# A change to a kernel

A Trainium2 kernel in raw Bass. Each change is traced through the code before it is run; then its result is given, and at the end why.

## The inputs

From the reference program:

~~~python
D_MODEL = 1024
BATCH = 1
SEQ = 256
DEPTH = 2
GRID_W = 64
CTX_LEN = 256
N_MIXERS = 2
N_ATTN_LAYERS = (DEPTH + 1) // 2
N_POOL_LAYERS = DEPTH // 2
N_MOD = 6
N_HEADS = 8
HEAD_DIM = 64
V_DIM = 2 * HEAD_DIM
ROPE_THETA = 10000.0
Q_BLOCK = 128
POOL_WINDOWS = (2, 4, 8, 16)
N_POOL_GROUPS = 4
POOL_GROUP_DIM = D_MODEL // N_POOL_GROUPS
N_EXPERTS = 32
N_EXPERT_GROUPS = 4
EXPERTS_PER_GROUP = N_EXPERTS // N_EXPERT_GROUPS
TOP_K = 2
D_EXPERT = D_MODEL // 2
MOE_BLOCK = 256
NORM_EPS = 1e-6
kernel_name = 'hybrid_diffattn_pool_moe_dit'
_drawn_inputs = setup_inputs
def setup_inputs(seed: int = 0) -> dict:
    key = jax.random.key(seed)
    ks = jax.random.split(key, 26)
    f32 = jnp.float32
    D = D_MODEL
    G = POOL_GROUP_DIM
    def nrm(k, shape, scale):
        return jax.random.normal(k, shape, f32) * scale
    return {
        'x': nrm(ks[0], (BATCH, SEQ, D), 1.0),
        'c': nrm(ks[1], (BATCH, D), 1.0),
        'ctx': nrm(ks[2], (BATCH, CTX_LEN, D), 1.0),
        'c_ctx': nrm(ks[3], (D,), 1.0),
        'ada_w': nrm(ks[4], (DEPTH, D, N_MOD * D), 0.5 * D ** -0.5),
        'ada_b': nrm(ks[5], (DEPTH, N_MOD * D), 0.01),
        'norm1_g': 1.0 + nrm(ks[6], (DEPTH, D), 0.05),
        'norm2_g': 1.0 + nrm(ks[7], (DEPTH, D), 0.05),
        'attn_w_in': nrm(ks[8], (N_ATTN_LAYERS, D, 3 * D), D ** -0.5),
        'attn_w_out': nrm(ks[9], (N_ATTN_LAYERS, N_HEADS * V_DIM, D), (N_HEADS * V_DIM) ** -0.5),
        'attn_q_gain': 1.0 + nrm(ks[10], (N_ATTN_LAYERS, HEAD_DIM), 0.05),
        'attn_k_gain': 1.0 + nrm(ks[11], (N_ATTN_LAYERS, HEAD_DIM), 0.05),
        'attn_lq1': nrm(ks[12], (N_ATTN_LAYERS, HEAD_DIM), 0.1),
        'attn_lk1': nrm(ks[13], (N_ATTN_LAYERS, HEAD_DIM), 0.1),
        'attn_lq2': nrm(ks[14], (N_ATTN_LAYERS, HEAD_DIM), 0.1),
        'attn_lk2': nrm(ks[15], (N_ATTN_LAYERS, HEAD_DIM), 0.1),
        'attn_sub_gain': 1.0 + nrm(ks[16], (N_ATTN_LAYERS, V_DIM), 0.05),
        'pool_w_in': nrm(ks[17], (N_POOL_LAYERS, D, D), D ** -0.5),
        'pool_w_group': nrm(ks[18], (N_POOL_LAYERS, N_POOL_GROUPS, G, G), G ** -0.5),
        'pool_scale': 1.0 + nrm(ks[19], (N_POOL_LAYERS, D), 0.1),
        'pool_w_out': nrm(ks[20], (N_POOL_LAYERS, D, D), D ** -0.5),
        'router_w': nrm(ks[21], (D, N_EXPERTS), D ** -0.5),
        'router_b': nrm(ks[22], (N_EXPERTS,), 0.01),
        'moe_w_gate': nrm(ks[23], (DEPTH, N_EXPERTS, D, D_EXPERT), D ** -0.5),
        'moe_w_up': nrm(ks[24], (DEPTH, N_EXPERTS, D, D_EXPERT), D ** -0.5),
        'moe_w_down': nrm(ks[25], (DEPTH, N_EXPERTS, D_EXPERT, D), D_EXPERT ** -0.5),
    }
def setup_inputs(seed=0):
    import zlib
    import numpy as np
    out = dict(_drawn_inputs(seed))
    spreads = {}
    factors = {'attn_q_gain': 5.665, 'attn_lq2': 8.0, 'router_b': 3.139}
    for name, (base, spread) in spreads.items():
        noise = np.random.default_rng([zlib.crc32(name.encode()), seed]).standard_normal(out[name].shape)
        drawn = base * np.exp(spread * noise) if base else spread * noise
        out[name] = jnp.asarray(drawn.astype(out[name].dtype))
    for name, factor in factors.items():
        out[name] = (out[name] * factor).astype(out[name].dtype)
    return out
~~~

## The kernel

This version passes the check below. Parts that the changes do not touch are left out, as marked.

~~~python
import math
from contextlib import ExitStack
import numpy as np
import concourse.bass as bass
from concourse import mybir
F32 = mybir.dt.float32
BF16 = mybir.dt.bfloat16
I32 = mybir.dt.int32
ALU = mybir.AluOpType
ACT = mybir.ActivationFunctionType
AX = mybir.AxisListType.X
P = 128
D = 1024
KC = D // P
SEQ = 256
NT = SEQ // P
HEADS, HD = 8, 64
EPS = 1e-6
LAM_INIT = 0.8 - 0.6 * math.exp(-0.3 * 0)
SCALE = HD ** -0.5
NE, NG, PER_G = 32, 4, 8
# ... lines 22 to 43 stand in the diff
N_VEC = V_ADA + 64
R_QG, R_KG, R_LQ, R_RB = 0, 64, 128, 384
N_ROW = 416
# ... lines 47 to 53 left out
def constants():
    c = np.zeros((P, N_CONST_D), np.float32)
    r = np.arange(P)
    c[:, C_ID:C_ID + P] = np.eye(P)
# ... lines 58 to 70 stand in the diff
    t = np.arange(SEQ)
    ar = (t // 64).astype(np.float32)[:, None] * inv
    ac = (t % 64).astype(np.float32)[:, None] * inv
# ... lines 74 to 79 left out
def program(nc, x_d, ctx_d, ada_w, ada_b, w_in, w_out, pool_in, pool_grp, pool_out, router_w,
            w_gate, w_up, w_down, vec_d, row_d, const_d, rope_d, inv_n_d, out_d):
    stack = ExitStack()
    with stack:
        def sb(name, n, dt=F32):
            return stack.enter_context(nc.sbuf_tensor(name, [P, n], dt))
        def sem(name):
# ... lines 87 to 95 stand in the diff
        rope_g = sb("rope_g", 4 * 2 * HD)
        ccols = sb("ccols", KC * 32)
# ... lines 98 to 100 left out
        ov_info = sb("ov_info", 8, I32)
        PS = stack.enter_context(nc.psum_tensor("PS", [P, 8, 512], F32))
        def bank(i, n=1):
            return PS[:, i, :] if n == 1 else PS[:, i:i + n, :].rearrange("p b n -> p (b n)")
        ident = const[:, C_ID:C_ID + P]
# ... lines 106 to 112 left out
        work = 28672
# ... lines 114 to 120 left out
        xn0 = ring[:, work + 5120:work + 7168].rearrange("p (t d) -> p t d", t=NT)
        rope_raw = ring[:, work + 7168:work + 7424].rearrange("p (a t d) -> p a t d", a=2, t=NT)
# ... lines 123 to 128 stand in the diff
        wmix = ring[:, work + 3072:work + 4096].rearrange("p (b n) -> p b n", b=2)
        wT = ring[:, work + 4096:work + 5120].rearrange("p (b c n) -> p b c n", b=2, c=4)
# ... lines 131 to 139 stand in the diff
        slot = [ring[:, 12288 * i:12288 * (i + 1)] for i in range(3)]
# ... lines 141 to 162 stand in the diff
        def t2(ap):
            return ap.rearrange("p (t e) -> p t e", t=NT)
# ... lines 165 to 174 left out
        ssn, msn = stat[:, 12:14], stat[:, 14:16]
# ... lines 176 to 183 left out
        def col(l, what):
            c = 32 * l + 8 * what
            return cols[:, c:c + 8]
# ... lines 187 to 191 left out
        rw_in, bias0_in, bias1_in = sem("rw_in"), sem("bias0_in"), sem("bias1_in")
        unit_in = [[sem(f"unit_in_{u}_{half}") for half in range(2)] for u in range(3)]
        w_in_s = {n: sem(f"w{n}_in") for n in "vqo"}
        chain = sem("chain")
        zeroed, minus_half, silu_c, lam_sum, lam_exp = (sem(n) for n in ("zeroed", "minus_half", "silu_c", "lam_sum", "lam_exp"))
        ss_ready, ms_ready, pow_done, xn0_ready = (sem(n) for n in ("ss_ready", "ms_ready", "pow_done", "xn0_ready"))
        mod_mm, mod_raw, mod_fin, mod_used, ada_acc = (sem(n) for n in ("mod_mm", "mod_raw", "mod_fin", "mod_used", "ada_acc"))
        xt_x, xt_c, h_x, h_c = (sem(n) for n in ("xt_x", "xt_c", "h_x", "h_c"))
        proj_done, proj_used, sq_ready, qn_ready, kq_tr, kq_in = (sem(n) for n in ("proj_done", "proj_used", "sq_ready", "qn_ready", "kq_tr", "kq_in"))
        scored, max_ready, exp_done, w_ready, w_tr, wT_ready, pv_done, o_ready, on_ready, o_tr, oT_ready = (
            sem(n) for n in ("scored", "max_ready", "exp_done", "w_ready", "w_tr", "wT_ready", "pv_done", "o_ready", "on_ready", "o_tr", "oT_ready"))
        op_done, x_upd, ssn_ready, xn_ready, nt_tr, h2_v, h2_a = (sem(n) for n in ("op_done", "x_upd", "ssn_ready", "xn_ready", "nt_tr", "h2_v", "h2_a"))
        rt_part, rt_sb, rt_logit, lg_ready, lg_exp, rt_sel, rt_cnt, routed = (sem(n) for n in ("rt_part", "rt_sb", "rt_logit", "lg_ready", "lg_exp", "rt_sel", "rt_cnt", "routed"))
        pin_in, pout_in, invn_in, u_done, up_ready, d_ready, y1_done, y1_ready, po_done = (
            sem(n) for n in ("pin_in", "pout_in", "invn_in", "u_done", "up_ready", "d_ready", "y1_done", "y1_ready", "po_done"))
        diag_in, spread_in, spread_mm = sem("diag_in"), sem("spread_in"), sem("spread_mm")
        out_stored, borders = sem("out_stored"), sem("borders")
        class Layer:
            def __init__(self, l):
                self.l = l
                self.gu_in = [sem(f"gu_in{l}_{i}") for i in range(3)]
# ... lines 213 to 223 stand in the diff
        ov_slot = [L.slot(NE - 1) for L in layers]
        block = stack.enter_context(nc.Block())
        @block.sync
        def _(sp):
            def rows_of(w, c0, n):
                return w.rearrange("(k p) n -> p k n", p=P)[:, :, c0:c0 + n]
            def load_expert(L, e, s, freed=False):
                for part in range(2):
                    if freed:
                        sp.wait_ge((L.gu_half, L.gu_done)[part], e - 2)
                    for a, w in enumerate((w_gate, w_up)):
                        sp.dma_start(gu_w[s][:, a, 4 * part:4 * part + 4, :],
                                     w[L.l, e].rearrange("(p k) f -> p k f", p=P)[:, 4 * part:4 * part + 4, :]
                                     ).then_inc((L.gu_in, L.gu2_in)[part][s], 16)
# ... lines 238 to 289 left out
            for L in layers:
# ... lines 291 to 306 left out
                n_ov = sp.value_load(ov_info[0:1, OVER:OVER + 1], min_val=0, max_val=OVER)
# ... lines 308 to 316 left out
                if L.l == 0:
# ... lines 318 to 320 left out
                    sp.dma_start(TMP[:, 0:1024], inv_n_d[0].partition_broadcast(P)).then_inc(invn_in, 16)
# ... lines 322 to 326 left out
        def _(pool):
            nc.gpsimd.memset(mhalf[:, :], -0.5).then_inc(minus_half, 1)
            pool.wait_ge(minus_half, 1)
            def inverse_root(n, ap):
                pool.wait_ge(ms_ready, n + 1)
                nc.gpsimd.tensor_tensor(ap, ap, mhalf[:, 0:ap.shape[1]], ALU.pow).then_inc(pow_done, 1)
            inverse_root(0, ms0[:, 0:2])
            inverse_root(1, ms0[:, 2:4])
            for n in range(6):
# ... lines 336 to 343 stand in the diff
            def ada_mm(i, u):
                if i == 0:
# ... lines 346 to 348 left out
                for half in range(2):
                    pe.wait_ge(unit_in[u][half], 16 * UNIT_LOADS[u].index(i) + 16)
# ... lines 351 to 501 left out
            def norm_transpose(n):
                pe.wait_ge(xn_ready, 2 * n + 2)
                for k in range(KC):
                    if k >= 4:
                        pe.wait_ge((h2_v, h2_a)[k % 2], 4 * n + (k - 4) // 2 + 1)
                    for t in range(NT):
                        ins = tr(PS[:, 4 + k % 4, P * t:P * t + P], xn[:, t, P * k:P * k + P], ident)
                    ins.then_inc(nt_tr, 1)
# ... lines 510 to 516 stand in the diff
                                 start=c == 0, stop=c == 1)
                ins.then_inc(rt_part, 1)
# ... lines 519 to 524 left out
                chosen = t2(rt(8))
# ... lines 526 to 529 left out
                mm(PS[:, 2, 64:96], ones, chosen[:, 1, :], start=False, stop=True).then_inc(rt_cnt, 1)
            def accumulate_zero(start, done=None):
                z = ccols[:, :].bitcast(BF16)
                for b in range(4):
# ... lines 534 to 555 stand in the diff
            def down(s):
                for c in range(4):
# ... lines 558 to 563 left out
            def combine():
                for t in range(NT):
                    for f in range(2):
# ... lines 567 to 615 stand in the diff
                step(BODY * TURNS, 0, TURNS)
                step(BODY * TURNS + 1, 1, TURNS, last=True)
                n_ov = pe.value_load(ov_info[0:1, OVER:OVER + 1], min_val=0, max_val=OVER)
                s = ov_slot[L.l]
# ... lines 620 to 639 stand in the diff
            route_products(layers[0])
            experts(layers[0])
# ... lines 642 to 672 left out
        def _(act):
            A = nc.scalar.activation
# ... lines 675 to 712 left out
            def kq_copy(m):
                act.wait_ge(kq_tr, m + 1)
                src = bank(2, 2).rearrange("p (h t) -> p h t", h=HEADS)
# ... lines 716 to 720 left out
            def exponentials(u):
# ... lines 722 to 725 left out
                for m in range(2):
                    ins = A(probs[:, b, m, :], bank(4 + 2 * b + m), ACT.Exp, bias=ust(b, 2 + m),
                            scale=SCALE, accum_out=ust(b, 4 + m))
                ins.then_inc(exp_done, 1)
            def outputs(g):
                act.wait_ge(o_tr, g + 1)
                A(oT[:, 4 * (g % 2):4 * (g % 2) + 4, P * (g // 2):P * (g // 2) + P],
                  bank((2, 2, 0, 1)[g]).rearrange("p (j n) -> p j n", j=4), ACT.Identity,
                  scale=vec[:, V_SUB:V_SUB + 1]).then_inc(oT_ready, 1)
            for n in range(10):
# ... lines 736 to 738 left out
                src = bank(4 + 2 * (n % 2), 2)
# ... lines 740 to 761 left out
            for u in range(16):
# ... lines 763 to 771 left out
                    output_copy(u - 1)
                if u in (6, 10, 14):
# ... lines 774 to 781 stand in the diff
                for t in range(NT):
                    act.wait_ge(x_upd, 4 * n + 2 * t + 2)
                    if n or t:
                        act.wait_ge(ssn_ready, 2 * n + t)
                    A(bank(0, 2), x_sb[:, t, :], ACT.Square, accum_out=ssn[:, t:t + 1]).then_inc(ssn_ready, 1)
                for k in range(1, KC, 2):
                    act.wait_ge(nt_tr, 8 * n + k + 1)
                    A(h2T[:, k, :], PS[:, 4 + k % 4, 0:256], ACT.Identity, bias=col(l, what + 1)[:, k:k + 1],
                      scale=col(l, what)[:, k:k + 1]).then_inc(h2_a, 1)
            def route_part(L):
                act.wait_ge(rt_part, L.l + 1)
# ... lines 793 to 852 stand in the diff
                if b < 2:
                    act.wait_ge(borders, 1)
                else:
                    act.wait_ge(d_ready, b // 2)
                nc.scalar.copy(up[:, b % 2, PAD:PAD + SEQ], PS[:, 4 + b % 4, 0:256]).then_inc(up_ready, 1)
            for q in range(8):
                act.wait_ge(y1_done, q + 1)
                A(y1T[:, q, :], PS[:, 4 + q % 4, 0:256], ACT.Identity, scale=vec[:, V_PS + q:V_PS + q + 1]).then_inc(y1_ready, 1)
# ... lines 861 to 863 left out
            for q in range(4):
                t, half = q // 2, slice(512 * (q % 2), 512 * (q % 2) + 512)
                act.wait_ge(x_upd, 12 + q + 1)
                act.dma_start(out_d[0, P * t:P * t + P, half], x_sb[:, t, half]).then_inc(out_stored, 16)
            act.wait_ge(out_stored, 64)
        @block.vector
        def _(dve):
            V = nc.vector
            linked = [0]
            def link(ins):
                linked[0] += 1
                ins.then_inc(chain, 1)
                dve.wait_ge(chain, linked[0])
# ... lines 877 to 891 left out
            for a, r in ((0, R_QG), (2, R_KG)):
# ... lines 893 to 895 left out
                for t in range(NT):
                    to = tab[:, a + 1, t].rearrange("p (q h n) -> p q h n", q=2, h=2)
# ... lines 898 to 905 left out
            def mod_use(i):
# ... lines 907 to 915 left out
                parts = bank(0, 2).rearrange("p (k j m) -> p k j m", k=KC, j=4)
# ... lines 917 to 1064 left out
            def residual(g, first, wait):
                for q in range(4):
# ... lines 1067 to 1069 left out
                    half = slice(512 * (q % 2), 512 * (q % 2) + 512)
                    link(V.tensor_tensor(res_t, bank(first + q), gate_row[g][:, half], ALU.mult))
                    xs = x_sb[:, q // 2, half]
                    V.tensor_tensor(xs, xs, res_t, ALU.add).then_inc(x_upd, 1)
            def norm_part(n, l, what):
                for t in range(NT):
                    dve.wait_ge(ssn_ready, 2 * n + t + 1)
                    dve.wait_ge(x_upd, 4 * n + 2 * t + 2)
                    V.tensor_scalar(msn[:, t:t + 1], ssn[:, t:t + 1], 1.0 / D, EPS, ALU.mult, ALU.add).then_inc(ms_ready, 1)
# ... lines 1079 to 1085 left out
                for k in range(0, KC, 2):
                    dve.wait_ge(nt_tr, 8 * n + k + 1)
                    V.tensor_scalar(h2T[:, k, :], PS[:, 4 + k % 4, 0:256], col(l, what)[:, k:k + 1],
                                    col(l, what + 1)[:, k:k + 1], ALU.mult, ALU.add).then_inc(h2_v, 1)
            def across(ap, n=NE):
                return ap.unsqueeze(2).broadcast_to([P, NT, n])
            def row(c, n, m=NT):
# ... lines 1093 to 1105 stand in the diff
                link(V.reduce_max(mx, pr, AX))
                V.tensor_tensor(pr, pr, across(mx), ALU.subtract).then_inc(lg_ready, 1)
# ... lines 1108 to 1142 left out
                V.tensor_tensor(chosen, oh1, oh2, ALU.add).then_inc(rt_sel, 1)
                link(V.tensor_tensor(v12, v1, v2, ALU.add))
                link(V.reciprocal(v12, v12))
                V.tensor_tensor(gate[:, 0:2], v1, v12, ALU.mult)
# ... lines 1147 to 1155 stand in the diff
                link(V.tensor_tensor_scan(cum, const[:, C_ONES:C_ONES + 32], ov, 0.0, ALU.mult, ALU.add))
                link(V.tensor_tensor(before, cum, ov, ALU.subtract))
# ... lines 1158 to 1161 left out
                    ins = V.tensor_tensor(oh, pd, oh, ALU.mult)
                link(ins)
# ... lines 1164 to 1207 stand in the diff
                        hidden(e + 2)
                with dve.Fori(0, TURNS) as it:
                    for c in range(BODY):
                        step(BODY * it + c, c, it)
# ... lines 1212 to 1226 stand in the diff
                            lower_outputs(0).then_inc(L.ov_dve, 1)
            residual(0, 4, lambda q: dve.wait_ge(op_done, q + 1))
# ... lines 1229 to 1232 left out
            residual(1, 0, lambda q: dve.wait_ge(layers[0].acc_done, q + 1))
# ... lines 1234 to 1255 left out
def kernel(**inputs):
# ... lines 1257 to 1264 left out
    row = np.concatenate([a[n].reshape(-1) for n in ("attn_q_gain", "attn_k_gain", "attn_lq1", "attn_lk1", "attn_lq2",
                                                     "attn_lk2", "router_b")])[None]
    const, rope, inv_n = constants()
# ... lines 1268 to 1275 left out
~~~

## The check

Each version is built for the chip and then run in the instruction-level simulator with its race detector on. The run must end, and the outputs must be finite and agree with the reference within bounds. A version can fail by a data race, a semaphore race, a deadlock, NaN or inf, wrong values, a read of memory that it has not written, or a refusal by the build. The simulator fills memory that was never written with NaN and refuses most reads of bytes that still belong to an earlier tile.

## Change 1, to the kernel above

~~~diff
--- before.py
+++ after.py
@@ -22,22 +22,20 @@
 FF = 512
 SLOTS = 64
 OVER = (2 * SEQ) // (SLOTS + 1)
-GRP = 3
-BODY = 2 * GRP
+PAIR = 2 * SLOTS
+BODY = 6
 TURNS = NE // BODY
-GW = GRP * SLOTS
+HALF = SEQ
 WINDOWS = (2, 4, 8, 16)
 PAD = max(WINDOWS) // 2
 UP = SEQ + 2 * PAD
 C_ID, C_TRI, C_ONES, C_SEL = 0, 128, 256, 384
 C_IOTA = 512
-C_STACK = C_IOTA + GW
+C_STACK = C_IOTA + HALF
 C_W4 = C_STACK + 32
 C_W32 = C_W4 + 4
-C_BASE = C_W32 + 32
-C_DELTA = C_BASE + 32
-C_TILE = C_DELTA + 32
-N_CONST = C_TILE + 8
+C_DELTA = C_W32 + 32
+N_CONST = C_DELTA + 32
 C_DIAG = N_CONST
 N_CONST_D = C_DIAG + 16
 V_C, V_N1, V_N2, V_PS, V_SUB, V_ADA = 0, 16, 32, 48, 56, 57
@@ -58,13 +56,11 @@
     c[:, C_TRI:C_TRI + P] = r[:, None] < r[None, :]
     c[:, C_ONES:C_ONES + P] = 1
     c[::32, C_SEL:C_SEL + P] = 1
-    c[:, C_IOTA:C_IOTA + GW] = np.arange(GW)
+    c[:, C_IOTA:C_IOTA + HALF] = np.arange(HALF)
     c[:, C_STACK:C_STACK + 32] = r[:, None] % 32 == np.arange(32)
     c[:, C_W4:C_W4 + 4] = NG - np.arange(4)
     c[:, C_W32:C_W32 + 32] = NE - np.arange(32)
-    c[:, C_BASE:C_BASE + 32] = SLOTS * np.arange(32)
     c[:, C_DELTA:C_DELTA + 32] = NE * SLOTS - SLOTS - SLOTS * np.arange(32)
-    c[:, C_TILE:C_TILE + 8] = np.arange(8)
     c[:, C_DIAG:C_DIAG + 16] = r[:, None] % 16 == np.arange(16)
     half = HD // 2
     inv = (10000.0 ** (-np.arange(0, half, 2, dtype=np.float32) / half)).astype(np.float32)
@@ -87,9 +83,10 @@
             return stack.enter_context(nc.semaphore(name))
         ring = sb("ring", 36864)
         X = sb("X", 2048)
-        HT = sb("HT", 4096)
-        KT = sb("KT", 4096)
-        QT = sb("QT", 2048)
+        KQH = sb("KQH", 10240)
+        KT = KQH[:, 0:4096]
+        QT = KQH[:, 4096:6144]
+        HT = KQH[:, 6144:10240]
         TMP = sb("TMP", 2048)
         const = sb("const", N_CONST)
         vec = sb("vec", N_VEC)
@@ -123,6 +120,7 @@
         rows = ring[:, work + 7424:work + 7424 + N_ROW]
         lam_t = ring[:, work + 7840:work + 7968]
         diag = ring[:, work + 7968:work + 7984]
+        nt_tmp = ring[:, work + 7984:work + 8016]
         spread_t = rb[:, 0:768].rearrange("p (i b k) -> p i b k", i=6, b=16)
         spread_l = ra[:, 0:768]
         probs = ring[:, work + 1024:work + 3072].rearrange("p (b m n) -> p b m n", b=2, m=2)
@@ -131,9 +129,9 @@
         o_sb = ring[:, work + 5120:work + 6144].rearrange("p (b n) -> p b n", b=8)
         ctx_sb = TMP[:, :].rearrange("p (t d) -> p t d", t=NT)
         hT = HT[:, :].rearrange("p (k t) -> p k t", k=KC)
-        oT = HT[:, 0:2048].rearrange("p (h t) -> p h t", h=HEADS)
-        h2T = HT[:, 0:2048].rearrange("p (k t) -> p k t", k=KC)
-        gate_row = [TMP[:, 0:1024], TMP[:, 1024:2048], HT[:, 2048:3072], HT[:, 3072:4096]]
+        oT = HT[:, 2048:4096].rearrange("p (h t) -> p h t", h=HEADS)
+        h2T = HT[:, 2048:4096].rearrange("p (k t) -> p k t", k=KC)
+        gate_row = [TMP[:, 0:1024], TMP[:, 1024:2048], HT[:, 0:1024], HT[:, 1024:2048]]
         kT = KT[:, :].rearrange("p (h t) -> p h t", h=HEADS)
         qT = QT[:, :].rearrange("p (h t) -> p h t", h=HEADS)
         xn = KT[:, 0:2048].rearrange("p (t d) -> p t d", t=NT)
@@ -141,22 +139,24 @@
         gu_w = [s[:, 0:8192].rearrange("p (a k f) -> p a k f", k=KC, a=2) for s in slot]
         dn_w = [s[:, 8192:12288].rearrange("p (c n) -> p c n", c=4) for s in slot]
         dn_rows = [s[:, 8192:12288].rearrange("p (a b n) -> p a b n", a=2, b=2) for s in slot]
-        xsT = [KT[:, 2048:2048 + KC * GW].rearrange("p (k n) -> p k n", k=KC),
-               QT[:, 0:KC * GW].rearrange("p (k n) -> p k n", k=KC)]
-        silu_sb = KT[:, 3584:3840]
-        h_sb = KT[:, 3840:4096]
-        h_pairs = h_sb.rearrange("p (b q) -> p q b", b=2)
-        res_t = KT[:, 3584:4096]
+        xd0 = 2048
+        dense = KQH[:, xd0:xd0 + 4096].rearrange("p (k n) -> p k n", k=KC)
+        xw = [KT[:, 512 * b:512 * b + 512].rearrange("p (k n) -> p k n", k=KC) for b in range(2)]
+        res_t = QT[:, 0:512]
         rw = QT[:, 1536:1792].rearrange("p (k e) -> p k e", k=KC)
         part_lg = QT[:, 1792:2048]
-        sg = HT[:, 0:768].rearrange("p (t n) -> p t n", t=NT)
-        s01 = HT[:, 768:1152].rearrange("p (t n) -> p t n", t=NT)
-        t_sb = HT[:, 1152:1664]
-        part = [rope_g[:, 0:384].rearrange("p (t n) -> p t n", t=NT), HT[:, 1664:2048].rearrange("p (t n) -> p t n", t=NT)]
+        sg = HT[:, 2048:2304].rearrange("p (t n) -> p t n", t=NT)
+        t_sb = HT[:, 2560:3072]
+        silu_sb = HT[:, 3072:3328]
+        h_sb = HT[:, 3328:3584]
+        h_pairs = h_sb.rearrange("p (b q) -> p q b", b=2)
+        picked = HT[:, 3584:4096].rearrange("p (t n) -> p t n", t=NT)
+        part = [rope_g[:, 256 * a:256 * a + 256].rearrange("p (t n) -> p t n", t=NT) for a in range(2)]
+        part_d = rope_g[:, :].rearrange("p (t n) -> p t n", t=NT)
         y_sb = TMP[:, 0:1024]
-        route = sb("route", 16)
-        pos, gate, pcur = (route[:, 4 * i:4 * i + 4] for i in range(3))
-        nt_tmp = sb("nt_tmp", 32)
+        route = sb("route", 20)
+        pos, gate, pcur, dpos, dpos2 = (route[:, 4 * i:4 * i + 4] for i in range(5))
+        first_slot = HT[:, 2304:2304 + NE + 8].bitcast(I32)
         mhalf = sb("mhalf", 16)
         def rt(i, n=64):
             return TMP[:, 64 * i:64 * i + n]
@@ -213,11 +213,11 @@
                 self.gu2_in = [sem(f"gu2_in{l}_{i}") for i in range(3)]
                 self.gu_half = sem(f"gu_half{l}")
                 self.dn_in = [sem(f"dn_in{l}_{i}") for i in range(3)]
-                (self.shifted, self.parts, self.sg_done, self.s_ready, self.xg_done, self.xs_done, self.gu_done,
+                (self.slots_known, self.picked, self.chosen, self.sg_ready, self.xg_done, self.xs_v, self.xs_a, self.xw_ready, self.gu_done,
                  self.silu_done, self.h_ready, self.tr_done, self.t_ready, self.dn_done, self.y_v, self.y_a, self.acc_done) = (
-                    sem(f"{n}{l}") for n in ("shifted", "parts", "sg_done", "s_ready", "xg_done", "xs_done", "gu_done",
+                    sem(f"{n}{l}") for n in ("slots_known", "picked", "chosen", "sg_ready", "xg_done", "xs_v", "xs_a", "xw_ready", "gu_done",
                                              "silu_done", "h_ready", "tr_done", "t_ready", "dn_done", "y_v", "y_a", "acc_done"))
-                self.ov_in, self.ov_pe, self.ov_act, self.ov_dve = (sem(f"ov_{n}{l}") for n in ("in", "pe", "act", "dve"))
+                self.ov_in, self.ov_pe, self.ov_act, self.ov_dve, self.ov_xw = (sem(f"ov_{n}{l}") for n in ("in", "pe", "act", "dve", "xw"))
             def slot(self, e):
                 return (e + self.l) % 3
         layers = [Layer(0), Layer(1)]
@@ -336,8 +336,36 @@
                 inverse_root(2 + n, msk)
             for g in range(4):
                 inverse_root(8 + g, oms[:, 4 * g:4 * g + 4])
-            for n in range(6):
+            def windows(L):
+                def window(e, b):
+                    slot0 = pool.value_load(first_slot[0:1, e:e + 1] if isinstance(e, int) else first_slot[0:1, bass.ds(e, 1)],
+                                            min_val=0, max_val=2 * SEQ)
+                    return nc.gpsimd.tensor_copy(xw[b], KQH[:, bass.ds(slot0 + xd0, 4096)].rearrange("p (k n) -> p k n", k=KC)[:, :, 0:SLOTS])
+                pool.wait_ge(L.slots_known, 1)
+                pool.wait_ge(L.xs_v, 8)
+                pool.wait_ge(L.xs_a, 8)
+                for e in (1, 2):
+                    window(e, e % 2).then_inc(L.xw_ready, 1)
+                with pool.Fori(0, (NE - 3) // 2) as it:
+                    for c in range(2):
+                        pool.wait_ge(L.gu_done, 2 * it + (2 + c))
+                        window(2 * it + (3 + c), (3 + c) % 2).then_inc(L.xw_ready, 1)
+                pool.wait_ge(L.gu_done, NE - 2)
+                window(NE - 1, (NE - 1) % 2).then_inc(L.xw_ready, 1)
+                pool.wait_ge(routed, L.l + 1)
+                n_ov = pool.value_load(ov_info[0:1, OVER:OVER + 1], min_val=0, max_val=OVER)
+                with pool.If(n_ov > 0):
+                    pool.wait_ge(L.gu_done, NE)
+                    with pool.Fori(0, OVER) as i:
+                        with pool.If(i < n_ov):
+                            pool.wait_ge(L.dn_done, NE + i)
+                            window(i + NE, 0).then_inc(L.ov_xw, 1)
+            inverse_root(12, msn[:, 0:1])
+            inverse_root(13, msn[:, 1:2])
+            windows(layers[0])
+            for n in range(2, 6):
                 inverse_root(12 + n, msn[:, n % 2:n % 2 + 1])
+            windows(layers[1])
         @block.tensor
         def _(pe):
             mm, tr = nc.tensor.matmul, nc.tensor.transpose
@@ -510,7 +538,7 @@
                 pe.wait_ge(h2_v, 4 * n + 4)
                 pe.wait_ge(h2_a, 4 * n + 4)
             def route_products(L):
-                pe.wait_ge(rw_in, 16)
+                pe.wait_ge(rw_in, 16 * (L.l + 1))
                 for c in range(2):
                     for j in range(4):
                         ins = mm(PS[32 * j:32 * j + 32, 0, 0:256], rw[:, 2 * j + c, :], h2T[:, 2 * j + c, :],
@@ -534,22 +562,22 @@
                     ins = mm(bank(b), z[:, 0:128], z[:, :], start=start, stop=not start, skip_group_check=True)
                     if done:
                         ins.then_inc(done, 1)
-            def gather(k0, n, dst):
-                for c in range(2):
-                    for t in range(NT):
-                        ins = mm(PS[:, dst, GW * c:GW * c + n], xn[:, t, P * (k0 + c):P * (k0 + c) + P], s01[:, t, 0:n],
-                                 start=t == 0, stop=t == NT - 1)
+            def gather(half, k):
+                b = 4 + k % 4 if half == 0 else (7, 3)[k % 2]
+                for t in range(NT):
+                    ins = mm(PS[:, b, 0:HALF], xn[:, t, P * k:P * k + P], picked[:, t, :],
+                             start=t == 0, stop=t == NT - 1)
                 return ins
-            def gate_up(s, xs, j, ks):
+            def gate_up(s, xs, ks):
                 for k in ks:
                     for f in range(2):
-                        ins = mm(PS[64 * f:64 * f + 64, 4, :], xs[:, k, SLOTS * j:SLOTS * j + SLOTS],
+                        ins = mm(PS[64 * f:64 * f + 64, 4, :], xs[:, k, 0:SLOTS],
                                  gu_w[s][:, :, k, 256 * f:256 * f + 256], start=k == 0, stop=k == KC - 1)
                 return ins
-            def transposes(first):
-                if first is not None:
+            def transposes(s2):
+                if s2 is not None:
                     for t in range(NT):
-                        tr(PS[:, 5, P * t:P * t + P], sg[:, t, first:first + P], ident)
+                        tr(PS[:, 5, P * t:P * t + P], s2[:, t, :], ident)
                 for c in range(2):
                     ins = tr(PS[:, 5, 256 + P * c:256 + P * c + P], h_sb[:, P * c:P * c + P], ident)
                 return ins
@@ -567,49 +595,48 @@
                         mm(bank(2 * t + f), t_sb[:, P * t:P * t + P], y_sb[:, 512 * f:512 * f + 512], start=False, stop=False,
                            skip_group_check=True)
             def experts(L):
-                pe.wait_ge(L.s_ready, 1)
-                for r in range(4):
-                    if r >= 2:
-                        pe.wait_ge(L.xs_done, r - 1)
-                    gather(2 * r, GW, 7 - r % 2).then_inc(L.xg_done, 1)
-                pe.wait_ge(routed, L.l + 1)
+                pe.wait_ge(L.picked, 1)
+                for k in range(KC):
+                    if k >= 4:
+                        pe.wait_ge((L.xs_v, L.xs_a)[k % 2], (k - 4) // 2 + 1)
+                    gather(0, k).then_inc(L.xg_done, 1)
+                pe.wait_ge(L.gu_in[L.slot(0)], 32)
+                pe.wait_ge(L.xs_v, 4)
+                pe.wait_ge(L.xs_a, 4)
+                gate_up(L.slot(0), dense, range(4)).then_inc(L.gu_half, 1)
+                pe.wait_ge(L.gu2_in[L.slot(0)], 32)
+                gate_up(L.slot(0), dense, range(4, KC)).then_inc(L.gu_done, 1)
+                pe.wait_ge(L.picked, 2)
+                for k in range(KC):
+                    if k >= 2:
+                        pe.wait_ge((L.xs_v, L.xs_a)[k % 2], 4 + k // 2)
+                    gather(1, k).then_inc(L.xg_done, 1)
+                pe.wait_ge(L.sg_ready, 1)
+                pe.wait_ge(L.xs_a, 8)
                 accumulate_zero(True)
-                pe.wait_ge(L.gu_in[L.slot(0)], 32)
-                pe.wait_ge(L.xs_done, 4)
-                gate_up(L.slot(0), xsT[0], 0, range(4)).then_inc(L.gu_half, 1)
-                pe.wait_ge(L.gu2_in[L.slot(0)], 32)
-                gate_up(L.slot(0), xsT[0], 0, range(4, KC)).then_inc(L.gu_done, 1)
                 def step(e, c, it, last=False):
-                    j, n = c % GRP, c + 1
+                    n = c + 1
                     pe.wait_ge(L.h_ready, e + 1)
-                    transposes(None if c % 2 else SLOTS * c).then_inc(L.tr_done, 1)
+                    if c % 2 == 0:
+                        pe.wait_ge(L.sg_ready, 3 * it + (c // 2 + 1))
+                    transposes(None if c % 2 else sg).then_inc(L.tr_done, 1)
                     if not last:
                         pe.wait_ge(L.gu_in[L.slot(n)], (2 * it + n // 3) * 32 + 32)
-                        if n % GRP == 0:
-                            pe.wait_ge(L.xs_done, (2 * it + n // 3) * 4 + 4)
-                        gate_up(L.slot(n), xsT[n // GRP % 2], n % GRP, range(4)).then_inc(L.gu_half, 1)
+                        pe.wait_ge(L.xw_ready, e + 1)
+                        gate_up(L.slot(n), xw[n % 2], range(4)).then_inc(L.gu_half, 1)
                     pe.wait_ge(L.t_ready, e + 1)
                     pe.wait_ge(L.dn_in[L.slot(c)], (2 * it + c // 3) * 16 + 16)
                     if c % 2:
                         pe.wait_ge(L.y_v, e)
                         pe.wait_ge(L.y_a, e)
                     down(L.slot(c)).then_inc(L.dn_done, 1)
-                    more = not last and c < BODY and j < 2 and not isinstance(it, int)
-                    if more:
-                        if j == 0:
-                            pe.wait_ge(L.s_ready, 2 * it + c // 3 + 2)
-                        pe.wait_ge(L.xs_done, (2 * it + c // 3) * 4 + 4 + 2 * j)
-                        gather(4 * j, GW, 7).then_inc(L.xg_done, 1)
                     if not last:
                         pe.wait_ge(L.gu2_in[L.slot(n)], (2 * it + n // 3) * 32 + 32)
-                        gate_up(L.slot(n), xsT[n // GRP % 2], n % GRP, range(4, KC)).then_inc(L.gu_done, 1)
+                        gate_up(L.slot(n), xw[n % 2], range(4, KC)).then_inc(L.gu_done, 1)
                     if c % 2:
                         pe.wait_ge(L.y_v, e + 1)
                         pe.wait_ge(L.y_a, e + 1)
                         combine()
-                    if more:
-                        pe.wait_ge(L.xs_done, (2 * it + c // 3) * 4 + 5 + 2 * j)
-                        gather(4 * j + 2, GW, 7).then_inc(L.xg_done, 1)
                 with pe.Fori(0, TURNS) as it:
                     for c in range(BODY):
                         step(BODY * it + c, c, it)
@@ -620,20 +647,15 @@
                 with pe.If(n_ov > 0):
                     with pe.Fori(0, OVER) as i:
                         with pe.If(i < n_ov):
-                            pe.wait_ge(L.ov_dve, 6 * i + 4)
-                            for r in range(4):
-                                if r:
-                                    pe.wait_ge(L.ov_act, 7 * i + r)
-                                gather(2 * r, SLOTS, 7).then_inc(L.ov_pe, 1)
-                            pe.wait_ge(L.ov_act, 7 * i + 4)
+                            pe.wait_ge(L.ov_xw, i + 1)
                             pe.wait_ge(L.ov_in, 48 * i + 48)
-                            gate_up(s, xsT[1], 0, range(KC)).then_inc(L.ov_pe, 1)
-                            pe.wait_ge(L.ov_dve, 6 * i + 5)
-                            transposes(GW).then_inc(L.ov_pe, 1)
-                            pe.wait_ge(L.ov_act, 7 * i + 6)
+                            gate_up(s, xw[0], range(KC)).then_inc(L.ov_pe, 1)
+                            pe.wait_ge(L.ov_dve, 5 * i + 4)
+                            transposes(sg).then_inc(L.ov_pe, 1)
+                            pe.wait_ge(L.ov_act, 3 * i + 2)
                             down(s).then_inc(L.dn_done, 1)
-                            pe.wait_ge(L.ov_dve, 6 * i + 6)
-                            pe.wait_ge(L.ov_act, 7 * i + 7)
+                            pe.wait_ge(L.ov_dve, 5 * i + 5)
+                            pe.wait_ge(L.ov_act, 3 * i + 3)
                             combine()
                 accumulate_zero(False, L.acc_done)
             norm_transpose(0)
@@ -774,8 +796,10 @@
                     outputs((u - 6) // 4)
             output_copy(15)
             outputs(3)
+            def load_router():
+                act.dma_start(rw, router_w.rearrange("(p k) e -> p k e", p=P)).then_inc(rw_in, 16)
             act.wait_ge(scored, 16)
-            act.dma_start(rw, router_w.rearrange("(p k) e -> p k e", p=P)).then_inc(rw_in, 16)
+            load_router()
             act.wait_ge(oT_ready, 4)
             act.wait_ge(mod_used, 12)
             def norm_part(n, l, what):
@@ -793,60 +817,51 @@
                 nc.scalar.copy(part_lg, PS[:, 0, 0:256]).then_inc(rt_sb, 1)
                 act.wait_ge(lg_ready, L.l + 1)
                 A(rt(0), rt(0), ACT.Exp).then_inc(lg_exp, 1)
-            def spread(L, xs, k0, n, src):
-                for c in range(2):
-                    k = k0 + c
-                    ins = A(xs[:, k, 0:n], PS[:, src, GW * c:GW * c + n], ACT.Identity,
-                            bias=col(L.l, 3)[:, k:k + 1], scale=col(L.l, 2)[:, k:k + 1])
-                return ins
+            def spread(L, half, k):
+                b = 4 + k % 4 if half == 0 else (7, 3)[k % 2]
+                act.wait_ge(L.xg_done, 8 * half + k + 1)
+                A(dense[:, k, HALF * half:HALF * half + HALF], PS[:, b, 0:HALF], ACT.Identity,
+                  bias=col(L.l, 3)[:, k:k + 1], scale=col(L.l, 2)[:, k:k + 1]).then_inc(L.xs_a, 1)
             def upper_outputs(second):
                 return nc.scalar.copy(y_sb[64 * second:64 * second + 64, 512:1024], PS[64:128, 6, :])
             def experts(L):
-                for r in range(4):
-                    act.wait_ge(L.xg_done, r + 1)
-                    spread(L, xsT[0], 2 * r, GW, 7 - r % 2).then_inc(L.xs_done, 1)
+                for k in range(1, KC, 2):
+                    spread(L, 0, k)
                 act.wait_ge(L.gu_done, 1)
                 A(silu_sb, PS[:, 4, 0:256], ACT.Silu).then_inc(L.silu_done, 1)
-                def step(e, c, it, last=False):
-                    j = c % GRP
+                for k in range(1, KC, 2):
+                    spread(L, 1, k)
+                def step(e, c, last=False):
                     act.wait_ge(L.tr_done, e + 1)
                     a = 256 * (c % 2)
                     nc.scalar.copy(t_sb[:, a:512], PS[:, 5, a:512]).then_inc(L.t_ready, 1)
                     act.wait_ge(L.dn_done, e + 1)
                     upper_outputs(c % 2).then_inc(L.y_a, 1)
-                    more = not isinstance(it, int) and j < 2
-                    if more:
-                        act.wait_ge(L.xg_done, (2 * it + c // 3) * 4 + 5 + 2 * j)
-                        spread(L, xsT[(c // 3 + 1) % 2], 4 * j, GW, 7).then_inc(L.xs_done, 1)
                     if not last:
                         act.wait_ge(L.gu_done, e + 2)
                         act.wait_ge(L.h_ready, e + 1)
                         A(silu_sb, PS[:, 4, 0:256], ACT.Silu).then_inc(L.silu_done, 1)
-                    if more:
-                        act.wait_ge(L.xg_done, (2 * it + c // 3) * 4 + 6 + 2 * j)
-                        spread(L, xsT[(c // 3 + 1) % 2], 4 * j + 2, GW, 7).then_inc(L.xs_done, 1)
                 with act.Fori(0, TURNS) as it:
                     for c in range(BODY):
-                        step(BODY * it + c, c, it)
-                step(BODY * TURNS, 0, TURNS)
-                step(BODY * TURNS + 1, 1, TURNS, last=True)
+                        step(BODY * it + c, c)
+                step(BODY * TURNS, 0)
+                step(BODY * TURNS + 1, 1, last=True)
                 act.wait_ge(routed, L.l + 1)
                 n_ov = act.value_load(ov_info[0:1, OVER:OVER + 1], min_val=0, max_val=OVER)
                 with act.If(n_ov > 0):
                     with act.Fori(0, OVER) as i:
                         with act.If(i < n_ov):
-                            for r in range(4):
-                                act.wait_ge(L.ov_pe, 6 * i + r + 1)
-                                spread(L, xsT[1], 2 * r, SLOTS, 7).then_inc(L.ov_act, 1)
-                            act.wait_ge(L.ov_pe, 6 * i + 5)
+                            act.wait_ge(L.ov_pe, 2 * i + 1)
                             A(silu_sb, PS[:, 4, 0:256], ACT.Silu).then_inc(L.ov_act, 1)
-                            act.wait_ge(L.ov_pe, 6 * i + 6)
+                            act.wait_ge(L.ov_pe, 2 * i + 2)
                             nc.scalar.copy(t_sb, bank(5)).then_inc(L.ov_act, 1)
                             act.wait_ge(L.dn_done, NE + i + 1)
                             upper_outputs(0).then_inc(L.ov_act, 1)
             norm_part(0, 0, 2)
             route_part(layers[0])
             experts(layers[0])
+            act.wait_ge(layers[0].acc_done, 4)
+            load_router()
             norm_part(1, 1, 0)
             for b in range(8):
                 act.wait_ge(u_done, b + 1)
@@ -1093,13 +1108,13 @@
                 return const[:, c:c + n].unsqueeze(1).broadcast_to([P, m, n])
             def routing(L):
                 pr, pm, t, oh1, oh2, srt = (t2(rt(i)) for i in range(6))
-                chosen, pd = t2(rt(8)), t2(rt(9))
+                chosen, td = t2(rt(8)), t2(rt(9))
                 sm = rt(10, 64)
                 mx, z, tm, v1, v2, v12 = (sm[:, 2 * i:2 * i + 2] for i in range(6))
                 gs, gt = sm[:, 16:24].rearrange("p (t g) -> p t g", t=NT), sm[:, 24:32].rearrange("p (t g) -> p t g", t=NT)
                 gsel, gm1 = sm[:, 32:40].rearrange("p (t g) -> p t g", t=NT), sm[:, 40:48].rearrange("p (t g) -> p t g", t=NT)
-                ov, cum, before = rt(11, 32), rt(11, 64)[:, 32:64], rt(12, 32)
-                late, tile_e, cnt = rt(12, 64)[:, 32:64], rt(7, 8), rt(6)[:, 0:32]
+                cnt = rt(6)[:, 0:32]
+                dcum, dsel_all, dsel = rt(15, 32), rt(13, 128), (t2(rt(13)), t2(rt(14)))
                 dve.wait_ge(rt_logit, L.l + 1)
                 lg = PS[:, 1, 0:64].rearrange("p (t e) -> p t e", t=NT)
                 link(V.tensor_tensor(pr, lg, rbias[:, :].unsqueeze(1).broadcast_to([P, NT, NE]), ALU.add))
@@ -1147,9 +1162,31 @@
                 link(V.tensor_tensor(gate[:, 2:4], v2, v12, ALU.mult))
                 dve.wait_ge(rt_cnt, L.l + 1)
                 ranks = PS[:, 2, 0:64].rearrange("p (t e) -> p t e", t=NT)
-                V.tensor_tensor(t, ranks, row(C_BASE, NE), ALU.add)
+                link(V.tensor_copy(cnt, PS[:, 2, 64:96]))
+                link(V.tensor_tensor_scan(dcum, const[:, C_ONES:C_ONES + 32], cnt, 0.0, ALU.mult, ALU.add))
+                link(V.tensor_tensor(dstart, dcum, cnt, ALU.subtract))
+                link(V.tensor_tensor(td, ranks, dstart.unsqueeze(1).broadcast_to([P, NT, NE]), ALU.add))
+                for oh, to in ((oh1, dsel[0]), (oh2, dsel[1])):
+                    ins = V.tensor_tensor(to, td, oh, ALU.mult)
+                link(ins)
+                link(V.reduce_sum(dpos, dsel_all.rearrange("p (a e) -> p a e", e=NE), AX))
+            dstart = rt(15)[:, 32:64]
+            def pick(at):
+                for t in range(NT):
+                    ins = V.tensor_scalar(part_d[:, t, :], const[:, C_IOTA:C_IOTA + HALF], at[:, t:t + 1], None, ALU.is_equal)
+                link(ins)
+                for t in range(NT):
+                    ins = V.scalar_tensor_tensor(picked[:, t, :], const[:, C_IOTA:C_IOTA + HALF], at[:, 2 + t:3 + t], part_d[:, t, :],
+                                                 ALU.is_equal, ALU.add)
+                return ins
+            def positions(L):
+                pd, late, tile_e, cnt = t2(rt(9)), rt(12, 64)[:, 32:64], rt(7, 8), rt(6)[:, 0:32]
+                oh1, oh2, t = t2(rt(3)), t2(rt(4)), t2(rt(2))
+                ov, cum, before = rt(11, 32), rt(11, 64)[:, 32:64], rt(12, 32)
+                ranks = PS[:, 2, 0:64].rearrange("p (t e) -> p t e", t=NT)
+                V.tensor_copy(first_slot[:, 0:NE], dstart).then_inc(L.slots_known, 1)
+                V.scalar_tensor_tensor(t, row(C_IOTA, NE), float(SLOTS), ranks, ALU.mult, ALU.add)
                 V.tensor_scalar(pd, ranks, SLOTS - 0.5, None, ALU.is_ge)
-                link(V.tensor_copy(cnt, PS[:, 2, 64:96]))
                 link(V.tensor_scalar(ov, cnt, SLOTS + 0.5, None, ALU.is_ge))
                 for n in range(2, SEQ // SLOTS):
                     link(V.scalar_tensor_tensor(ov, cnt, SLOTS * n + 0.5, ov, ALU.is_ge, ALU.add))
@@ -1164,44 +1201,66 @@
                 link(V.reduce_sum(pos, rt(3, 128).rearrange("p (a e) -> p a e", e=NE), AX))
                 link(V.tensor_copy(pcur, pos))
             def overflow_tiles(L):
-                cum, tile_e = rt(11, 64)[:, 32:64], rt(7, 8)
+                ov, cum, before, tile_e = rt(5, 32), rt(11, 64)[:, 32:64], rt(12, 32), rt(7, 8)
                 cmp = rt(0, 7 * 32).rearrange("p (i e) -> p i e", i=OVER)
-                link(V.tensor_tensor(cmp, cum.unsqueeze(1).broadcast_to([P, OVER, NE]),
-                                     const[:, C_TILE:C_TILE + OVER].unsqueeze(2).broadcast_to([P, OVER, NE]), ALU.is_le))
-                link(V.reduce_sum(tile_e[:, 0:OVER], cmp, AX))
+                cmp2 = rt(8, 7 * 32).rearrange("p (i e) -> p i e", i=OVER)
+                tile_s = rt(7, 24)[:, 8:16]
+                wide = [P, OVER, NE]
+                def tiles(c):
+                    return const[:, c:c + OVER].unsqueeze(2).broadcast_to(wide)
+                link(V.scalar_tensor_tensor(ov, before, -float(SLOTS), dstart, ALU.mult, ALU.add))
+                V.tensor_tensor(cmp2, before.unsqueeze(1).broadcast_to(wide), tiles(C_IOTA), ALU.is_le)
+                link(V.tensor_tensor(cmp, cum.unsqueeze(1).broadcast_to(wide), tiles(C_IOTA), ALU.is_le))
+                V.reduce_sum(tile_e[:, 0:OVER], cmp, AX)
+                link(V.tensor_tensor(cmp2, cmp2, cmp, ALU.subtract))
+                link(V.tensor_tensor(cmp2, cmp2, ov.unsqueeze(1).broadcast_to(wide), ALU.mult))
+                link(V.reduce_sum(tile_s[:, 0:OVER], cmp2, AX))
+                link(V.scalar_tensor_tensor(tile_s[:, 0:OVER], const[:, C_IOTA:C_IOTA + OVER], float(SLOTS), tile_s[:, 0:OVER], ALU.mult, ALU.add))
+                link(V.tensor_scalar(tile_s[:, 0:OVER], tile_s[:, 0:OVER], float(SLOTS), 2.0 * SEQ, ALU.add, ALU.min))
+                V.tensor_copy(first_slot[:, NE:NE + OVER], tile_s[:, 0:OVER])
                 link(V.tensor_copy(tile_e[:, OVER:OVER + 1], cum[:, NE - 1:NE]))
                 V.tensor_copy(ov_info[:, :], tile_e[:, 0:8]).then_inc(routed, 1)
                 dve.wait_ge(routed, L.l + 1)
-            def choose(n, g, parts, whole, binary, before=None):
-                if before is not None:
-                    dve.wait_ge(*before)
+            def choose(n, g, done, count, ready):
                 for a in range(2):
                     for t in range(NT):
                         i = 2 * a + t
                         ins = V.tensor_scalar(part[a][:, t, 0:n], const[:, C_IOTA:C_IOTA + n], pcur[:, i:i + 1],
                                               gate[:, i:i + 1], ALU.is_equal, ALU.mult)
-                ins.then_inc(parts[0], 1)
-                dve.wait_ge(*parts)
-                V.tensor_tensor(g, part[0][:, :, 0:n], part[1][:, :, 0:n], ALU.add).then_inc(whole[0], 1)
-                dve.wait_ge(*whole)
-                V.tensor_scalar(s01[:, :, 0:n], g, 0.0, None, ALU.is_gt).then_inc(binary, 1)
+                ins.then_inc(done, 1)
+                dve.wait_ge(done, count)
+                V.tensor_tensor(g, part[0][:, :, 0:n], part[1][:, :, 0:n], ALU.add).then_inc(ready, 1)
+            def spread_v(L, half, k):
+                b = 4 + k % 4 if half == 0 else (7, 3)[k % 2]
+                dve.wait_ge(L.xg_done, 8 * half + k + 1)
+                V.tensor_scalar(dense[:, k, HALF * half:HALF * half + HALF], PS[:, b, 0:HALF],
+                                col(L.l, 2)[:, k:k + 1], col(L.l, 3)[:, k:k + 1], ALU.mult, ALU.add).then_inc(L.xs_v, 1)
             def lower_outputs(second):
                 return V.tensor_copy(y_sb[64 * second:64 * second + 64, 0:512], PS[0:64, 6, :])
             def experts(L):
-                choose(GW, sg[:, :, 0:GW], (L.parts, 1), (L.sg_done, 1), L.s_ready)
-                overflow_tiles(L)
+                pick(dpos).then_inc(L.picked, 1)
+                link(V.tensor_scalar(dpos2, dpos, -float(HALF), None, ALU.add))
+                for k in range(0, KC, 2):
+                    spread_v(L, 0, k)
+                dve.wait_ge(L.xg_done, KC)
+                pick(dpos2).then_inc(L.picked, 1)
+                positions(L)
+                choose(PAIR, sg, L.chosen, 1, L.sg_ready)
                 def hidden(n):
                     dve.wait_ge(L.silu_done, n)
                     V.tensor_tensor(h_pairs, silu_sb.rearrange("p (q b) -> p q b", b=2),
                                     PS[:, 4, 256:512].rearrange("p (q b) -> p q b", b=2), ALU.mult).then_inc(L.h_ready, 1)
+                overflow_tiles(L)
                 hidden(1)
+                for k in range(0, KC, 2):
+                    spread_v(L, 1, k)
                 def step(e, c, it, last=False):
-                    if not isinstance(it, int) and c % GRP == 0:
-                        g = 2 * it + c // 3 + 1
-                        V.tensor_scalar(pcur, pcur, -float(GW), None, ALU.add).then_inc(L.shifted, 1)
-                        dve.wait_ge(L.shifted, g)
-                        b = (c // 3 + 1) % 2 * GW
-                        choose(GW, sg[:, :, b:b + GW], (L.parts, g + 1), (L.sg_done, g + 1), L.s_ready, (L.s_ready, g))
+                    if c % 2 == 0 and not isinstance(it, int):
+                        V.tensor_scalar(pcur, pcur, -float(PAIR), None, ALU.add).then_inc(L.chosen, 1)
+                        g = 3 * it + c // 2
+                        dve.wait_ge(L.chosen, 2 * g + 2)
+                        dve.wait_ge(L.tr_done, e + 1)
+                        choose(PAIR, sg, L.chosen, 2 * g + 3, L.sg_ready)
                     dve.wait_ge(L.dn_done, e + 1)
                     lower_outputs(c % 2).then_inc(L.y_v, 1)
                     if not last:
@@ -1212,15 +1271,15 @@
                 step(BODY * TURNS, 0, TURNS)
                 step(BODY * TURNS + 1, 1, TURNS, last=True)
                 link(V.tensor_scalar(pcur, pos, -float(NE * SLOTS - SLOTS), None, ALU.add))
-                link(V.memset(sg[:, :, GW + SLOTS:GW + P], 0.0))
+                link(V.memset(sg[:, :, SLOTS:PAIR], 0.0))
                 n_ov = dve.value_load(ov_info[0:1, OVER:OVER + 1], min_val=0, max_val=OVER)
                 with dve.If(n_ov > 0):
                     with dve.Fori(0, OVER) as i:
                         with dve.If(i < n_ov):
                             V.tensor_scalar(pcur, pcur, -float(SLOTS), None, ALU.add).then_inc(L.ov_dve, 1)
-                            dve.wait_ge(L.ov_dve, 6 * i + 1)
-                            choose(SLOTS, sg[:, :, GW:GW + SLOTS], (L.ov_dve, 6 * i + 2), (L.ov_dve, 6 * i + 3), L.ov_dve)
-                            dve.wait_ge(L.ov_act, 7 * i + 5)
+                            dve.wait_ge(L.ov_dve, 5 * i + 1)
+                            choose(SLOTS, sg[:, :, 0:SLOTS], L.ov_dve, 5 * i + 2, L.ov_dve)
+                            dve.wait_ge(L.ov_act, 3 * i + 1)
                             V.tensor_tensor(h_pairs, silu_sb.rearrange("p (q b) -> p q b", b=2),
                                     PS[:, 4, 256:512].rearrange("p (q b) -> p q b", b=2), ALU.mult).then_inc(L.ov_dve, 1)
                             dve.wait_ge(L.dn_done, NE + i + 1)
~~~

### Trace

1. The diff, hunk by hunk.
   - Constants: `C_IOTA` widens to 256; `C_BASE` and `C_TILE` go.
   - KT, QT and HT become views of `KQH` (10240).
   - `nt_tmp` moves into ring.
   - `oT`, `h2T` and `gate_row` swap halves of HT.
   - New `dense`, `xw`, `picked`, `first_slot`; `res_t` moves to QT; `route` grows to 20.
   - New semaphores `slots_known`, `picked`, `chosen`, `sg_ready`, `xs_v`, `xs_a`, `xw_ready`, `ov_xw`.
   - Pool gains `windows(L)`.
   - PE gathers all 512 slots densely, in two halves.
   - ACT and DVE split the spreads; the router weights are loaded twice.
   - DVE gains `pick` and `positions`, and reworks `overflow_tiles` and `choose`.

2. Space and layout. C_STACK=768, C_W4=800, C_W32=804, C_DELTA=836, N_CONST=868, N_CONST_D=884 (was 860). Growth is 24+4 floats and `nt_tmp` returns 32, so the net is -4 floats. `dense` is KQH 2048..6143, `xw` is KT 0..1023, `xn` is KT 0..2047. In HT: gate rows 0..2047, sg 2048..2303, first_slot 2304..2343, t_sb 2560..3071, silu 3072, h_sb 3328, picked 3584..4095. No two overlap except through h2T and xn, which are tested below.

3. Does `dense` clobber live data? It covers `rw` (KQH 5632..5887) and `part_lg` (5888..6143). Spreads wait for `xg_done`, which PE raises after its routing products, and MATMULs complete in program order. Layer 1 needs `rw` again: ACT waits `acc_done` 4, then `load_router()`, and PE waits `16 * (L.l + 1)`. Closed.

4. Gather half 0: k uses bank 4+k%4. For k=4, PE waits `xs_v` 1 (k=0, DVE); for k=5, `xs_a` 1; for k=7, `xs_a` 2. Expert 0 then writes bank 4 after `xs_v` 4 and `xs_a` 4, so banks 4 to 7 are evacuated. Its 64 columns start at slot 0, inside half 0, since the exclusive scan starts at 0.

5. Gather half 1: banks 7 and 3. k=2 waits `xs_v` 5, k=3 `xs_a` 5, k=7 `xs_a` 7. Can it hang? DVE runs `hidden(1)` before `spread_v(L, 1, k)`; that needs `silu_done` 1, from ACT after `gu_done` 1, which PE raised before half 1. `picked` 2 comes after `dve.wait_ge(L.xg_done, KC)`, which also protects `picked` from overwriting. No cycle. `accumulate_zero(True)` on banks 0 to 3 follows `sg_ready` 1 (DVE's last bank 2 read is earlier in its queue) and `xs_a` 8 (bank 3 evacuated by ACT).

6. Pool windows. They wait `xs_v` 8 and `xs_a` 8; each engine makes 4+4 increments, so the waits are exact. All gathers have then finished reading `xn`, so `xw` may overwrite it. Windows 1 and 2 give `xw_ready` 1, 2. At it=0, window 3 waits `gu_done` 2 (expert 1 done with xw[1]) and window 4 waits 3. Fourteen trips reach e=30; e=31 waits `gu_done` 30, when expert 29 has left xw[1]. PE step e waits `xw_ready` e+1, so step 30 wants 31, the total. Step 28 supplies `gu_done` 30. No deadlock.

7. Is the window in bounds and written? At slot0=512 the slice ends at 2048+512+4096=6656, within 10240. The last read column is 2048+512+3584+63=6207, that is HT 0..63, in gate_row[2], earlier part of hT. ACT waits `mod_used` 12 before the expert phase, and DVE's `slots_known` precedes Pool. Columns past an expert's end hold other finite rows, and sg gives them zero gate weight. GpSimd touches only SBUF here. Closed on the printed lines.

8. Slots. `dpos` is rank plus `dstart` summed through each one-hot, ordered (a,t), matching `at[:, t]` and `at[:, 2+t]`. `dpos2` subtracts 256 and fits route 16..19. dcum is TMP 960..991 and dstart 992..1023; y_sb overwrites them only after `dn_done` 1, which needs `h_ready` 1, after `overflow_tiles`. `t` rebuilds 64*e+rank as before.

9. `choose`. Initially `chosen` 1 and `sg_ready` 1. At even step g: shift makes `chosen` 2g+2, the parts 2g+3, `sg_ready` g+2. PE waits 3*it+c//2+1 = g+1. g=0: 1; g=7 (it=2, c=2): 8; the final e=30: 16, and DVE gave 1+15. DVE waits `tr_done` e+1 before rewriting sg; `h_ready` e+1 was already given by step e-1. Closed.

10. Overflow. One-hot is (before<=i)-(cum<=i); tile_s = dstart-64*before+64*i+64, the right column, capped at 512. cmp2 spans TMP 512..735; cum at 736 and before at 768 survive, ov moves to 320. Per trip: ov_dve 5, ov_act 3, ov_pe 2, matching 5i+4, 5i+5, 3i+1..3, 2i+1, 2i+2. Pool waits `dn_done` NE+i before reusing xw[0], then PE waits `ov_xw` i+1.

11. Could Pool's layer 0 load of `ov_info` race DVE's layer 1 write? With no overflow Pool sends nothing from the branch. But Pool next runs inverse roots 14 and 15, whose `pow_done` layer 1's norms depend on, so the load is earlier. Pool order also fits: roots 12 and 13, windows, 14 to 17, windows.

12. `res_t` at KQH 4096..4607 lies in `dense`. residual(1) waits `acc_done`, after PE consumed every window. In residual(0), `op_done` is later than the scores reading qT. The layer 1 pool mixer's buffers and the users of `nt_tmp` are left out. `nt_tmp`, now at ring 36656..36687, lies under slot 2 (24576..36863), so a use during expert loading would collide; no printed line shows one.

13. Weighing: counts, banks and aliases close. The riskiest new access is Pool's dynamic read of `KQH`, closed by `pool.wait_ge(L.xs_v, 8)`, `pool.wait_ge(L.xs_a, 8)` and the 6656 bound. The residual doubt is `nt_tmp`, a possible race in left-out lines. The forecast is a pass.

Verdict before the run: it passes the check (chance of passing: 77 in 100).

### Result

The version passed the check. It also gave the right result on a Trainium2 chip.

## Why change 1 passed

A near version failed with a data race:

~~~text
RaceCondition: Single-core race (core 0)
WRITE(TMP) without proper synchronization with prior op READ(TMP) which is DVE instruction #356, but this WRITE is only synchronized with DVE instructions through #355.
Prior Instruction I-4230 : DVE TensorScalarPtr out=[dt.float32@TMP_set+320:[[2048, 128], [1, 32]]] in=[dt.float32@TMP_set+768:[[2048, 128], [1, 32]], -64, dt.float32@TMP_set+992:[[2048, 128], [1, 32]]] op0=AluOpType.mult reverse0=False op1=AluOpType.add reverse1=False apply_transpose=False is_tensor_scalar_addr=False is_scalar_tensor_tensor=True is_tensor_tensor_scan=False negate_second_output=False  update:S[chain]++1
[cut]
~~~

From that version to this one:

~~~diff
--- before.py
+++ after.py
@@ -1251,8 +1251,8 @@
                     V.tensor_tensor(h_pairs, silu_sb.rearrange("p (q b) -> p q b", b=2),
                                     PS[:, 4, 256:512].rearrange("p (q b) -> p q b", b=2), ALU.mult).then_inc(L.h_ready, 1)
+                overflow_tiles(L)
                 hidden(1)
                 for k in range(0, KC, 2):
                     spread_v(L, 1, k)
-                overflow_tiles(L)
                 def step(e, c, it, last=False):
                     if c % 2 == 0 and not isinstance(it, int):
~~~

The easiest place to break is TMP, where `dstart` (columns 992 to 1023) and `before` (768 to 799) share space with `y_sb = TMP[:, 0:1024]`. `overflow_tiles(L)` reads both, while ACT's `upper_outputs(0)` writes columns 512 to 1023 after `dn_done` 1.

What keeps it right is the place of `overflow_tiles(L)`, ahead of `hidden(1)`. It ends with `dve.wait_ge(routed, L.l + 1)`, so its instructions are finished before DVE raises `h_ready` 1. PE waits for that before the transposes and `down`, so `dn_done` 1 comes after every read.

The near version raised `h_ready` 1 first and ran `overflow_tiles` last. The message names its first instruction: out TMP+320 (`ov`), in TMP+768 (`before`) and TMP+992 (`dstart`). The writer is cut off; it is likely `upper_outputs(0)`. The number fits: before `down`, PE waits `xw_ready` 1, and Pool gives that only after `xs_v` 8, the last `spread_v`. That spread is then likely DVE #355 and the unordered read #356.

The rule comes from the message: a write must be ordered after each earlier read of the same bytes. The skill page's overview likewise says engines synchronise only through semaphores.

The trace in hindsight. The forecast was right. Step 8 decided it: "only after `dn_done` 1, which needs `h_ready` 1, after `overflow_tiles`", exactly the order that the near version lacked. Step 13 ranked Pool's read of `KQH` as riskier.

Step 2 is false in "except through h2T and xn, which are tested below": `xn` is tested in step 6, `h2T` in none. Step 9 is false for e=0 in "was already given by step e-1": `hidden(1)` gives `h_ready` 1.

Steps 7, 11 and 12 rested partly on left-out lines (the gate row writes, the `pow_done` waits, the users of `nt_tmp`). Step 7 is therefore false in "Closed on the printed lines": no printed line writes HT 0..63. For the run made, the pass settles the `nt_tmp` doubt in the simulator, and the chip result was right too. Whether the overflow branch ran is not shown.

To carry over. When scratch columns lie under a buffer that another engine fills later, check that the last scratch read is placed before the semaphore increment that starts the chain to that fill, whenever a helper is moved around that increment.
